# A change to a kernel

A Trainium2 kernel in Tile. Each change is traced through the code before it is run; then its result is given, and at the end why.

## The inputs

From the reference program:

~~~python
D_MODEL = 1024
BATCH = 1
SEQ = 256
DEPTH = 2
CTX_LEN = 256
GRID_W = 64
ATTN_HEADS = 8
ATTN_KV_HEADS = 2
HEAD_DIM = 64
WINDOW = 128
WBLOCK = 128
ROPE_THETA = 10000.0
HG_HEADS = 4
HG_DK = 128
HG_DV = 128
HG_CHUNK = 64
N_EXPERTS = 16
EXPERT_FF = 1024
CAPACITY_FACTOR = 2
N_MOD = 6
LN_EPS = 1e-6
DEEPNORM_ALPHA = (2 * DEPTH) ** 0.25
DEEPNORM_BETA = (8 * DEPTH) ** -0.25
ATTN_Q_DIM = ATTN_HEADS * HEAD_DIM
ATTN_KV_DIM = ATTN_KV_HEADS * HEAD_DIM
HG_K_DIM = HG_HEADS * HG_DK
HG_V_DIM = HG_HEADS * HG_DV
IN_SIZES = (ATTN_Q_DIM, ATTN_KV_DIM, ATTN_KV_DIM, HG_K_DIM, HG_K_DIM, HG_K_DIM, HG_V_DIM, HG_V_DIM, D_MODEL, D_MODEL)
IN_DIM = sum(IN_SIZES)
kernel_name = 'hybrid_swa_hgrn2_ecmoe_diffusion_block'
_drawn_inputs = setup_inputs
def setup_inputs(seed: int = 0) -> dict:
    key = jax.random.key(seed)
    ks = jax.random.split(key, 24)
    f32 = jnp.float32
    def nrm(k, shape, scale):
        return jax.random.normal(k, shape, f32) * scale
    D = D_MODEL
    return {
        'x': nrm(ks[0], (BATCH, SEQ, D), 1.0),
        'c': nrm(ks[1], (BATCH, D), 1.0),
        'ctx': nrm(ks[2], (BATCH, CTX_LEN, D), 1.0),
        'c_ctx': nrm(ks[3], (D,), 1.0),
        'w_mod': nrm(ks[4], (DEPTH, D, N_MOD * D), D ** -0.5),
        'b_mod': nrm(ks[5], (DEPTH, N_MOD * D), 0.02),
        'w_in': nrm(ks[6], (DEPTH, D, IN_DIM), D ** -0.5),
        'attn_sink': nrm(ks[7], (DEPTH, ATTN_HEADS), 1.0),
        'hgrn_lb_fw': nrm(ks[8], (DEPTH, HG_K_DIM), 0.5),
        'hgrn_lb_bw': nrm(ks[9], (DEPTH, HG_K_DIM), 0.5),
        'hgrn_norm_g': 1.0 + nrm(ks[10], (DEPTH, HG_V_DIM), 0.02),
        'w_branch_attn': nrm(ks[11], (DEPTH, ATTN_Q_DIM, D), DEEPNORM_BETA * ATTN_Q_DIM ** -0.5),
        'w_branch_hgrn': nrm(ks[12], (DEPTH, HG_V_DIM, D), DEEPNORM_BETA * HG_V_DIM ** -0.5),
        'w_out': nrm(ks[13], (DEPTH, D, D), DEEPNORM_BETA * D ** -0.5),
        'w_router': nrm(ks[14], (DEPTH, D, N_EXPERTS), D ** -0.5),
        'w_gate': nrm(ks[15], (DEPTH, N_EXPERTS, D, EXPERT_FF), D ** -0.5),
        'w_up': nrm(ks[16], (DEPTH, N_EXPERTS, D, EXPERT_FF), D ** -0.5),
        'w_down': nrm(ks[17], (DEPTH, N_EXPERTS, EXPERT_FF, D), DEEPNORM_BETA * EXPERT_FF ** -0.5),
        'ln_g': 1.0 + nrm(ks[18], (DEPTH, 2, D), 0.02),
        'ln_b': nrm(ks[19], (DEPTH, 2, D), 0.02),
    }
def setup_inputs(seed=0):
    import zlib
    import numpy as np
    out = dict(_drawn_inputs(seed))
    spreads = {}
    factors = {'ctx': 10.899,
     'b_mod': 4.84,
     'attn_sink': 48.417,
     'hgrn_lb_fw': 22.03,
     'hgrn_lb_bw': 8.0,
     'hgrn_norm_g': 34.956}
    for name, (base, spread) in spreads.items():
        noise = np.random.default_rng([zlib.crc32(name.encode()), seed]).standard_normal(out[name].shape)
        drawn = base * np.exp(spread * noise) if base else spread * noise
        out[name] = jnp.asarray(drawn.astype(out[name].dtype))
    for name, factor in factors.items():
        out[name] = (out[name] * factor).astype(out[name].dtype)
    return out
~~~

## The kernel

This version passes the check below. Parts that the changes do not touch are left out, as marked.

~~~python
import itertools
import math
from contextlib import ExitStack
import numpy as np
import concourse.bass as bass
import concourse.tile as tile
from concourse import mybir
from concourse._compat import with_exitstack
F32 = mybir.dt.float32
F32R = mybir.dt.float32r
I32 = mybir.dt.int32
AF = mybir.ActivationFunctionType
ALU = mybir.AluOpType
AX = mybir.AxisListType
PSUM = bass.MemoryType.PSUM
D = 1024
KT = D // 128
DEPTH = 2
HEADS = 8
DH = 64
NE = 16
CAP = 32
FF = 1024
HH = 4
IN_DIM = 5376
EPS = 1e-6
ALPHA = (2 * DEPTH) ** 0.25
O_QA, O_KA, O_VA, O_QH, O_ZF, O_ZB, O_IH, O_GH, O_GA, O_GB = (
    0, 512, 640, 768, 1280, 1792, 2304, 2816, 3328, 4352)
C_ID, C_ROT, C_COS, C_SIN, C_WM, C_TRI, C_ONE, C_IOTA, C_SEL, C_SUM, C_END = (
    0, 128, 256, 512, 768, 1024, 1152, 1280, 1312, 1408, 1424)
NEG = -1.0e30
PRI = 100
CH = 150
SPOTS = 24
LATE = (8, 4)
BURST = (1, 5)
WMP = 12
AHEAD = (2, 7)
EARLY = ((7,),(7,))
def _shape_tables():
    cst = np.zeros((128, C_END), np.float32)
    cst[:, C_ID:C_ID + 128] = np.eye(128)
    rot = np.zeros((128, 128), np.float32)
    for m in range(128):
        if m % 32 < 16:
            rot[m + 16, m] = -1.0
        else:
            rot[m - 16, m] = 1.0
    cst[:, C_ROT:C_ROT + 128] = rot
    t = np.arange(256)
    inv = (np.float32(10000.0) ** (-np.arange(16, dtype=np.float32) / np.float32(16))).astype(np.float32)
    for p in range(128):
        d = p % 64
        pos = (t // 64 if d < 32 else t % 64).astype(np.float32)
        ang = (pos * inv[d % 16]).astype(np.float32)
        cst[p, C_COS:C_COS + 256] = np.cos(ang)
        cst[p, C_SIN:C_SIN + 256] = np.sin(ang)
    p, j = np.arange(128)[:, None], np.arange(128)[None, :]
    cst[:, C_WM:C_WM + 128] = np.where(j <= p, 0.0, NEG)
    cst[:, C_WM + 128:C_WM + 256] = np.where(j >= p, 0.0, NEG)
    cst[:, C_TRI:C_TRI + 128] = (p < j)
    cst[:, C_ONE:C_ONE + 128] = 1.0
    cst[:, C_IOTA:C_IOTA + 32] = np.arange(1, 33)[None, :]
    msk = np.zeros((128, 6, 32), np.int32)
    s, u = (np.arange(128) % 32)[:, None], np.arange(32)[None, :]
    for i, m in enumerate((0, 1, 2, 4, 8, 16)):
        if m == 0:
            msk[:, i] = (s == u)
        else:
            msk[:, i] = ((s // (2 * m)) == (u // (2 * m))) & ((s // m) % 2 != (u // m) % 2)
    for j in range(3):
        cst[:, C_SEL + 32 * j:C_SEL + 32 * j + 32] = (np.arange(32) % 2 == j - 1) if j else 1.0
    for e in range(NE):
        cst[np.arange(128) % 32 == e, C_SUM + e] = 1.0
    return cst, msk.reshape(128, 6 * 32)
def _dram(t, offset, pattern):
    return bass.AP(tensor=t.tensor, offset=t.offset + offset, ap=pattern)
def _view(t, offset, pattern):
    return bass.AP(tensor=t.tensor, offset=t.offset + offset, ap=[list(t.ap[0])] + pattern)
def pairs(v, k):
    return v[:, 256 * (k // 2) + k % 2:256 * (k // 2) + 256:2]
class HL:
    def __init__(self, hi, lo):
        self.hi, self.lo = hi, lo
    def __getitem__(self, k):
        return HL(self.hi[k], self.lo[k])
@with_exitstack
def tile_kernel(ctx, tc, x, c, ctx_in, c_ctx, w_mod, b_mod, w_in, attn_sink, lb_fw, lb_bw, norm_g,
# ... lines 90 to 92 left out
    def pool(stack, name, bufs=1, **kw):
        return stack.enter_context(tc.tile_pool(name=name, bufs=bufs, reuse_waits="tile", **kw))
    P = pool(ctx, "P")
    T = pool(ctx, "T")
    PS = ctx.enter_context(tc.tile_pool(name="PS", bufs=1, space=PSUM))
    def ps(tag, bufs):
        return PS.tile([128, 512], F32, name=tag, tag=tag, bufs=bufs)
    def acc():
        return ps("acc", 2)
    def tr():
        return ps("tr", 1)
    def hsb():
        return ps("hs", 1)
    def ob():
        return ps("o", 1)
    def mdb():
        return ps("md", 1)
    turn = [0]
    def tr3():
        turn[0] += 1
        return (tr, hsb, mdb)[turn[0] % 3]()
    def scb():
        return ps("sc", 2)
    def t2(name, tag="t2", bufs=2):
        return T.tile([128, 512], F32, name=name, tag=tag, bufs=bufs)
    def te(name):
        return t2(name, "te", 2)
    def tp(name):
        return t2(name, "tp", 1)
    def in_order(chain, ins):
        if chain:
            tc.add_manual_dep(ins.ins, chain[0].ins.name,
                              mybir.DependencyInfo(mybir.DependencyClass.NoSync, mybir.DependencyReason.DATA),
                              reason="order")
        chain[:] = [ins]
    def mm3(p, a, b, start, stop, **kw):
        mm(p, a.hi, b.hi, start=start, stop=False, **kw)
        mm(p, a.hi, b.lo, start=False, stop=False, **kw)
        mm(p, a.lo, b.hi, start=False, stop=stop, **kw)
    first = []
# ... lines 133 to 135 left out
    cst = P.tile([128, C_END], F32, name="cst")
    in_order(first, nc.sync.dma_start(cst[:, :128], cst_d[:, :128]))
    ident = cst[:, C_ID:C_ID + 128]
    nhalf = P.tile([128, 8], F32, name="nhalf")
    nc.gpsimd.memset(nhalf, -0.5)
    neg = P.tile([128, 1], F32, name="neg")
# ... lines 142 to 144 left out
    ccol = P.tile([128, 16], F32, name="ccol")
    nc.vector.tensor_copy(ccol, pt[:, :16])
    scol = P.tile([128, KT, 32], F32, name="scol")
    nc.gpsimd.memset(scol, 0.0)
    sg = P.tile([128, 16], F32, name="sg")
# ... lines 150 to 152 left out
    msk = P.tile([128, 6, 32], I32, name="msk")
    nc.gpsimd.dma_start(msk.rearrange("p b c -> p (b c)"), msk_d)
    sink = P.tile([128, DEPTH, HEADS], F32, name="sink")
# ... lines 156 to 161 left out
    cols = P.tile([128, 24], F32, name="cols")
    nc.vector.tensor_copy(cols, pt[:, :24])
    ng = cols[:, 16:24]
    lbc = P.tile([128, 2, HH], F32, name="lbc")
    olb = P.tile([128, 2, HH], F32, name="olb")
    lt = P.tile([128, 4, 2, HH], F32, name="lt")
# ... lines 168 to 179 left out
    MT = {l: P.tile([128, 12, 4, 2], F32, name=f"modT{l}") for l in range(DEPTH)}
    BM = P.tile([128, DEPTH, 12, 4], F32, name="bmod")
# ... lines 182 to 194 left out
    def mod_cols(l, pm, a, q0, dq, ns):
        nc.vector.tensor_copy(a, pm[:, 0:256])
        pt = mdb()
        for m in range(2):
            nc.tensor.transpose(pt[:, 128 * m:128 * m + 128], pairs(a, m) if q0 in (6, 8) else a[:, 128 * m:128 * m + 128], ident)
        pv = pt[:, 0:256].rearrange("p (m q j r) -> p q j m r", m=2, q=2, j=2)
        for s in range(ns):
            for q in range(2):
                nc.vector.tensor_tensor(MT[l][:, q0 + dq * q, :, s].rearrange("p (j m) -> p j m", j=2), pv[:, q, :, :, s],
                                        BM[:, l, q0 + dq * q].rearrange("p (j m) -> p j m", j=2), op=ALU.add)
    def mod_first(M0, g):
        pm = mdb()
        for k in range(0, KT, 2):
            w = M0.tile([128, 2, 2, 256], F32, name="wmod", bufs=8)
            for a in range(2):
                in_order(first, nc.sync.dma_start(w[:, :, a], _dram(w_mod, k * 128 * 6 * D + a * D + 256 * g,
                                                                    [[6 * D, 128], [128 * 6 * D, 2], [1, 256]])))
            for kk in range(2):
                for j in range(4):
                    mm(pm[32 * j:32 * j + 32, 0:128], scol[:, k + kk, :], w[:, kk, j // 2, 128 * (j % 2):128 * (j % 2) + 128],
                       start=(k + kk == 0), stop=(k + kk == KT - 1))
        a = t2("row")[:, 0:128]
        nc.vector.tensor_copy(a, pm[:, 0:128])
        pt = mdb()
        nc.tensor.transpose(pt[:, 0:128], a, ident)
        pv = pt[:, 0:128].rearrange("p (q b r) -> p q b r", q=2, b=2)
        m = 2 * (g % 2)
        for s in range(2):
            nc.vector.tensor_tensor(MT[0][:, g // 2:4:2, m:m + 2, s], pv[:, :, :, s], BM[:, 0, g // 2:4:2, m:m + 2], op=ALU.add)
    def mod_steps(l, q0, ns):
        state = {}
        def load(k, md):
            w = md.tile([128, 1024], F32, name="wmod", tag="wmod", bufs=2)
            ins = nc.sync.dma_start(w, _dram(w_mod, l * D * 6 * D + k * 128 * 6 * D + 512 * q0, [[6 * D, 128], [1, 1024]]))
            if first:
                in_order(first[:], ins)
            state[k] = w
        def work(k, md):
            if k == 0:
                state["p"] = mdb()
            pm, w = state["p"], state.pop(k)
            for j in range(4):
                mm(pm[32 * j:32 * j + 32, 0:256], scol[:, k, :], w[:, 256 * j:256 * j + 256],
                   start=(k == 0), stop=(k == KT - 1))
            if k < KT - 1:
                return
            mod_cols(l, pm, md.tile([128, 256], F32, name="mrow", tag="mrow", bufs=1), q0, 1, ns)
        return [(lambda md, k=k: load(k, md), lambda md, k=k: work(k, md)) for k in range(KT)]
    def mcol(l, sec, k, s):
        return MT[l][:, 2 * sec + k // 4, k % 4, s:s + 1]
    def bcast_rows(l, sec, dst, S, after=()):
        for s in range(S):
            for h in range(2):
                p = tr3()
                for m in range(4):
                    ins = nc.tensor.transpose(p[:, 128 * m:128 * m + 128],
                                              MT[l][:, 2 * sec + h, m, s:s + 1].to_broadcast([128, 128]), ident)
                    if after:
                        in_order(list(after), ins)
                nc.scalar.copy(dst[:, s, 512 * h:512 * h + 512], p)
    pows = []
    def ln_stats(src, n, seq=None):
        st = T.tile([128, 2, 6], F32, name="st", tag="st" + n, bufs=2)
        mv = T.tile([128, 3], F32, name="mv", tag="mv" + n, bufs=3)
        for h in range(2):
            ins = nc.vector.bn_stats(st[:, h], src[:, 512 * h:512 * h + 512])
            if seq is not None:
                in_order(seq, ins)
        return ln_scale(st, mv, seq)
    def ln_scale(st, mv, seq=None):
        ins = nc.vector.bn_aggr(mv[:, 0:2], st)
        if seq is not None:
            in_order(seq, ins)
        ins = nc.vector.tensor_scalar(mv[:, 2:3], mv[:, 1:2], EPS, None, op0=ALU.add)
        if seq is not None:
            in_order(seq, ins)
        pows.append(nc.gpsimd.tensor_tensor(mv[:, 2:3], mv[:, 2:3], nhalf[:, 0:1], op=ALU.pow))
        return mv[:, 0:1], mv[:, 2:3]
    def ln_plain(dst, src, act=False, both=False, seq=None):
        mu, r = ln_stats(src, "p", seq)
        if both:
            nc.vector.tensor_scalar(dst[:, 0:512], src[:, 0:512], mu, r, op0=ALU.subtract, op1=ALU.mult)
            dst, src = dst[:, 512:], src[:, 512:]
        if act:
            m = T.tile([128, 1], F32, name="mr", tag="mr", bufs=2)
            nc.gpsimd.tensor_tensor(m, mu, r, op=ALU.mult)
            pows.append(nc.gpsimd.tensor_tensor(m, m, neg, op=ALU.mult))
            nc.scalar.activation(dst, src, AF.Identity, bias=m, scale=r)
        else:
            nc.vector.tensor_scalar(dst, src, mu, r, op0=ALU.subtract, op1=ALU.mult)
    def ln_params(l, i, dst, after=None):
        for d, src in zip(dst, (ln_g, ln_b)):
            if after:
                in_order(after, nc.sync.dma_start(d, _dram(src, (2 * l + i) * D, [[0, 128], [1, D]])))
            else:
                nc.gpsimd.dma_start(d, _dram(src, (2 * l + i) * D, [[0, 128], [1, D]]))
    def ln_affine(dst, src, lnp, share=False):
        mu, r = ln_stats(src, "a")
        nc.vector.scalar_tensor_tensor(dst, src, mu, lnp[0], op0=ALU.subtract, op1=ALU.mult)
        if share:
            nc.scalar.mul(dst, dst, r)
            nc.gpsimd.tensor_add(dst, dst, lnp[1])
        else:
            nc.vector.scalar_tensor_tensor(dst, dst, r, lnp[1], op0=ALU.mult, op1=ALU.add)
    def transposed(xh, s, k, sink_fn, p):
        for j in range(2):
            for i in range(2):
                nc.tensor.transpose(p[:, 256 * j + 128 * i:256 * j + 128 * i + 128],
                                    xh(2 * s + i)[:, 128 * (k + j):128 * (k + j) + 128], ident)
        for j in range(2):
            sink_fn(k + j, p[:, 256 * j:256 * j + 256], j)
    def modulate(eng, o, i, l, sec_sh, sec_sc, k, s):
        if eng:
            nc.vector.tensor_scalar(o, i, mcol(l, sec_sc, k, s), mcol(l, sec_sh, k, s), op0=ALU.mult, op1=ALU.add)
        else:
            nc.scalar.activation(o, i, AF.Identity, bias=mcol(l, sec_sh, k, s), scale=mcol(l, sec_sc, k, s))
    def to_uT(l, uT, xh, streams, banks=None, ks=range(0, KT, 2)):
        for k in ks:
            for s in streams:
                u = te("u")
                def sink_fn(kk, p, j):
                    modulate(j, u[:, 256 * j:256 * j + 256], p, l, 0, 1, kk, s)
                transposed(xh, s, k, sink_fn, banks[(k // 2 + 2 * s) % 4]() if banks else (tr, hsb, scb, scb, ob, acc)[(k + s) % 6]())
                d = uT[:, k:k + 2, 256 * s:256 * s + 256]
                uv = u.rearrange("p (a b) -> p a b", a=2)
                cast[:] = [nc.scalar.copy(d.hi, uv)]
                sub = nc.vector.tensor_sub(d.lo, uv, d.hi)
        return sub
    XX = []
    ready = []
    cast = []
    sX, sZ = ExitStack(), ExitStack()
    def new_X():
        for i, v in enumerate((x, ctx_in)):
            XP = pool(sX if i else ctx, f"X{i}", side="right")
            xt = XP.tile([128, 2, D], F32, name=f"X{i}")
            nc.gpsimd.dma_start(xt, _dram(v, 0, [[D, 128], [128 * D, 2], [1, D]]))
            XX.extend(xt[:, j, :] for j in range(2))
        return XX
    def xh_first(s0):
        L = pool(s0, "L0")
        xh0 = L.tile([128, 4, D], F32, name="xh0")
        for t in range(4):
            xi = L.tile([128, D], F32, name="xi", bufs=4)
            nc.scalar.dma_start(xi, (x if t < 2 else ctx_in)[0, 128 * (t % 2):128 * (t % 2) + 128, :])
            ln_plain(xh0[:, t, :], xi)
        return lambda t: xh0[:, t, :]
    def front(l, fillers, X=None, finish=None):
        last = l == DEPTH - 1
        S = 1 if last else 2
        NT = 2 * S
        TQ = 128 * NT
        wbase = l * D * IN_DIM
        st = ExitStack()
        HLp = pool(st, f"HL{l}")
        RW = pool(st, f"RW{l}")
        WM = pool(st, f"WM{l}")
        sU, sC = ExitStack(), ExitStack()
        def raw(name):
            return RW.tile([128, 2048], F32, name=name, tag="raw", bufs=3 if last else 2)
# ... lines 355 to 360 left out
        def filler(f):
            if f:
                f[0](WM)
                behind.append(f[1])
            if len(behind) > 0 or not f and behind:
                behind.pop(0)(WM)
        def fill():
            todo[0] += 1
            for _ in range(BURST[1] if last and todo[0] == BURST[0] else 0):
                filler(fillers.pop(0))
                todo[1] += 1
            while fillers and todo[1] * SPOTS < (todo[0] - 2) * nfill:
                filler(fillers.pop(0))
                todo[1] += 1
        H = pool(st, f"H{l}")
        U = pool(sU, f"U{l}")
        attnT = H.tile([128, 4, TQ], F32, name="attnT", tag="attnT")
        hgT = H.tile([128, 4, TQ], F32, name="hgT")
        qT = H.tile([128, 4, TQ], F32, name="qT", tag="qT")
        uT = HL(*(U.tile([128, KT, 512], F32R, name="uT" + n) for n in "hl"))
        def split(w, k, Z=None, busy=None, held=None):
            n = w.shape[1]
            hi = (Z or HLp).tile([128, 2048], F32R, name="wh", tag="wh", bufs=2)[:, :n]
            lo = (Z or HLp).tile([128, 2048], F32R, name="wl", tag="wl", bufs=2)[:, :n]
            for i in range(2):
                r = slice(n // 2 * i, n // 2 * i + n // 2)
                ins = nc.scalar.copy(hi[:, r], w[:, r])
                if held:
                    in_order([held], ins)
            busy = busy or ((nc.vector, None), (nc.gpsimd, None))
            n //= len(busy)
            for i, (eng, after) in enumerate(busy):
                r = slice(n * i, n * i + n)
                ins = eng.tensor_sub(lo[:, r], w[:, r], hi[:, r])
                if after:
                    in_order([after], ins)
            return HL(*(v.rearrange("p (k n) -> p k n", k=k) for v in (hi, lo)))
        def cols_tile(*segs, busy=None, held=None):
            fill()
            w = raw("win")
            wv = w.rearrange("p (k n) -> p k n", k=KT)
            o = 0
            for off, n in segs:
                ins = nc.sync.dma_start(wv[:, :, o:o + n], _dram(w_in, wbase + off, [[IN_DIM, 128], [128 * IN_DIM, KT], [1, n]]))
                in_order(first if l == 0 and not chained else first[:], ins)
                o += n
            return split(w, KT, None, busy, held)
        def fm(w, j, n, p=None, ks=range(KT)):
            p = acc() if p is None else p
            for k in ks:
                mm3(p[:, :n], w[:, k, 128 * j:128 * j + 128], uT[:, k, 0:n], k == 0, k == KT - 1)
            return p
        def hg_q(h, w, j, p=None):
            p = p or fm(w, j, TQ)
            q = C.tile([128, TQ], F32, name="qraw", bufs=2)
            sgt = t2("sgt")
            nc.scalar.activation(sgt[:, :TQ], p[:, :TQ], AF.Sigmoid)
            nc.vector.tensor_mul(q, p[:, :TQ], sgt[:, :TQ])
            return q
        def hg_z(h, d, w, j, K, F, p=None):
            p = p or fm(w, j, 512)
            nc.scalar.activation(F[:, d], p, AF.Sigmoid)
            nc.scalar.activation(K[:, d], p, AF.Sigmoid, scale=-1.0)
            if l > 0:
                dd = 1 - d
                nc.vector.tensor_scalar(F[:, d], F[:, d], olb[:, dd, h:h + 1], lbc[:, dd, h:h + 1],
                                        op0=ALU.mult, op1=ALU.add)
                nc.vector.tensor_scalar(K[:, d], K[:, d], olb[:, dd, h:h + 1], None, op0=ALU.mult)
        def hg_chain(h, q, K, F):
            Q = C.tile([128, 2, TQ], F32, name="Q")
            Dg = C.tile([128, NT, 32], F32, name="Dg")
            AT = C.tile([128, NT, 128], F32, name="AT", bufs=2)
            A1 = C.tile([128, S, 2, 128], F32, name="A1")
            A2 = C.tile([128, 2, 256], F32, name="A2")
            def mask(i):
                return msk[:, i, None, :].to_broadcast([128, NT, 32])
            def sums(Pr, sel, p, start, stop):
                pr = Pr.rearrange("p (t b u) -> p b t u", b=4, u=32)
                for b in range(4):
                    mm(p[32 * b:32 * b + 32, 0:32 * NT].rearrange("p (t u) -> p t u", u=32),
                       cst[:, C_SEL + 32 * sel:C_SEL + 32 * sel + 32], pr[:, b], start=start, stop=stop)
            def take(i, p):
                pv = p[:, :32 * NT].rearrange("p (t u) -> p t u", u=32)
                if i == 0:
                    nc.vector.tensor_tensor(Dg, pv, mask(0), op=ALU.mult)
                else:
                    nc.vector.copy_predicated(Dg, mask(i), pv)
# ... lines 448 to 455 left out
            def update(m):
                f, nf = Fm[0], 512 // m
                if m < 128:
# ... lines 459 to 463 left out
                    fn = C.tile([128, 2, nf // 2], F32, name=f"F{2 * m}")
# ... lines 465 to 485 left out
            for i, m in ((3, 4), (4, 8), (5, 16)):
                KM = tp("KM")[:, :TQ]
# ... lines 488 to 540 left out
        def hg_out(h, A, ihv):
# ... lines 542 to 552 left out
            hg = C.tile([128, TQ], F32, name="hg")
            nc.scalar.activation(hg, p[:, :TQ], AF.Square)
            r = T.tile([128, 4], F32, name="hr", tag="hr", bufs=2)[:, :NT]
# ... lines 556 to 564 left out
        def rope(dst, praw):
            qr = t2("qr")
            nc.scalar.copy(qr[:, 0:256], praw)
            p = tr()
            mm(p[:, :256], cst[:, C_ROT:C_ROT + 128], qr[:, 0:256], start=True, stop=True)
            nc.vector.tensor_tensor(qr[:, 256:512], p[:, :256], cst[:, C_SIN:C_SIN + 256], op=ALU.mult)
            nc.gpsimd.tensor_mul(qr[:, 0:256], qr[:, 0:256], cst[:, C_COS:C_COS + 256])
            nc.vector.tensor_add(dst, qr[:, 0:256], qr[:, 256:512])
        def attention(s, i2, qT, kT, va):
# ... lines 574 to 578 left out
            for g in range(2):
                eT = C.tile([128, 4, 4, 128], F32, name="eT")
                for i in range(4):
# ... lines 582 to 589 left out
                    v4 = T.tile([128, 6], F32, name="v4", tag="v4", bufs=4)
# ... lines 591 to 612 left out
        def chains():
            nonlocal C, kT, va, ihv
            C = pool(sC, f"C{l}")
            kT = C.tile([128, 4, 512], F32, name="kT")
            va = C.tile([128, 4, 128], F32, name="va")
            ihv = C.tile([128, 4, 512], F32, name="ihv")
        def blk_gate(h, w, j, p=None):
            p = p or fm(w, j, TQ)
            nc.scalar.activation(hgT[:, h, :], p[:, :TQ], AF.Sigmoid)
            nc.vector.tensor_mul(hgT[:, h, :], hgT[:, h, :], p[:, :TQ])
        def blk_ka(w, j):
            p = fm(w, j, 512)
            kr = t2("kr")
            rope(kr[:, 0:256], p[:, 0:256])
            nc.scalar.copy(kr[:, 256:512], p[:, 256:512])
            for g in range(2):
                for h in range(2):
                    (nc.scalar.copy if h else nc.vector.tensor_copy)(kT[64 * h:64 * h + 64, 2 * g + h, :],
                                                                     kr[64 * g:64 * g + 64, :])
        def blk_va(w, j):
            p = fm(w, j, 512)
            vr = t2("vr")
            nc.scalar.copy(vr, p)
            pt = tr()
            for t in range(4):
                nc.tensor.transpose(pt[:, 128 * t:128 * t + 128], vr[:, 128 * t:128 * t + 128], ident)
            nc.vector.tensor_copy(va.rearrange("p a b -> p (a b)"), pt)
        def blk_qa(i, w, j):
            p = fm(w, j, TQ)
            rope(qT[:, i, 0:256], p[:, 0:256])
            if S == 2:
                nc.scalar.copy(qT[:, i, 256:512], p[:, 256:512])
        def blk_ih(j, w):
            for t in range(4):
                p = acc()
                for k in range(KT):
                    mm3(p[:, :256], uT[:, k, 128 * t:128 * t + 128], w[:, k, :], k == 0, k == KT - 1)
                nc.scalar.copy(ihv[:, t, 256 * j:256 * j + 256], p[:, :256])
        def head_w(h, i=None):
            if i is None:
                return [head_w(h, i) for i in range(2)]
            if i:
                return cols_tile((O_ZB + 128 * h, 128), (O_GH + 128 * h, 128))
            return cols_tile((O_QH + 128 * h, 128), (O_ZF + 128 * h, 128))
        def head_in(h, ps=None):
            K = C.tile([128, 2, 512], F32, name="K", bufs=2)
            F = C.tile([128, 2, 512], F32, name="F", bufs=2)
            w = None if ps else head_w(h, 0)
            q = hg_q(h, w, 0, ps and ps[0])
            hg_z(h, 1, w, 1, K, F, ps and ps[1])
            w = None if ps else head_w(h, 1)
            hg_z(h, 0, w, 0, K, F, ps and ps[2])
            with tc.high_priority(offset=CH):
                A = hg_chain(h, q, K, F)
            blk_gate(h, w, 1, ps and ps[3])
            return A
        def kv_in():
            nc.gpsimd.memset(kT[64:128, 0:4:2, :], 0.0)
            nc.gpsimd.memset(kT[0:64, 1:4:2, :], 0.0)
            w = cols_tile((O_KA, 256))
            blk_ka(w, 0)
            blk_va(w, 1)
        def q_in(i):
            w = cols_tile((O_QA + 256 * i, 256), busy=marks[i] if marks else None, held=held[i] if held else None)
            for j in range(2):
                blk_qa(2 * i + j, w, j)
        def ih_in(i):
            blk_ih(i, cols_tile((O_IH + 256 * i, 256)))
        marks, held = [], []
        def second(s):
            if s:
                t = X[2:4]
                for i in range(2):
                    finish(s, i)
                    ln_plain(t[i], X[2 * s + i], True, i == 1)
                to_uT(l, uT, lambda i: t[i - 2 * s], (s,))
                ready[:] = []
                sZ.close()
                sX.close()
                chains()
                return
            t = [v.rearrange("p a b -> p (a b)") for v in (attnT, hgT)]
            seq, p, m = [], [], T.tile([128, 2], F32, name="mr2", tag="mr2")
            def shift(i, mu, r):
                in_order(seq, nc.vector.scalar_tensor_tensor(m[:, i:i + 1], mu, -1.0, r, op0=ALU.mult, op1=ALU.mult))
            finish(0, 0, None, seq)
            for part in range(3):
                finish(0, 0, part, seq)
            mu, r = ln_stats(X[0], "p", seq)
            p.append(pows[-1])
            finish(0, 1, 0, seq)
            shift(0, mu, r)
            a = nc.scalar.activation(t[0], X[0], AF.Identity, bias=m[:, 0:1], scale=r)
            finish(0, 1, 1, seq)
            finish(0, 1, 2, seq)
            mu, r = ln_stats(X[1], "p", seq)
            p.append(pows[-1])
            shift(1, mu, r)
            nc.scalar.activation(t[1][:, 512:], X[1][:, 512:], AF.Identity, bias=m[:, 1:2], scale=r)
            in_order(seq, nc.vector.tensor_scalar(t[1][:, :512], X[1][:, :512], mu, r, op0=ALU.subtract, op1=ALU.mult))
            chain = to_uT(l, uT, lambda i: t[i], (0,), (scb, ob, scb, acc))
            ready[:] = [chain]
            marks.extend(([(nc.gpsimd, p[0])] * 3 + [(nc.gpsimd, p[1])], [(nc.vector, chain)] * 2))
            held.extend((None, a))
        sgs = {}
        def gate(b, n2):
            w = cols_tile(((O_GA, O_GB)[b] + 128 * n2, 256))
            for j in range(2):
                p = fm(w, j, TQ)
                v = H.tile([128, TQ], F32, name="sgs", tag="sgs", bufs=2 * ahead)
                nc.scalar.activation(v, p[:, :TQ], AF.Sigmoid)
                sgs[b, n2 + j] = v
        order = [(b, n2) for n2 in range(0, KT, 2) for b in range(2)]
        pending = list(order)
        def next_gate():
            gate(*pending.pop(0))
        att = lambda s, i: attention(s, i, qT, kT, va) if s < S else None
        A = {}
        if last:
            second(0)
            q_in(0)
            q_in(1)
# ... lines 735 to 751 left out
        else:
            with ExitStack() as s0:
                xh0 = xh_first(s0)
                M0 = pool(s0, "M0")
                segs = ((O_QH, O_ZF), (O_ZB, O_GH))
                ws0, rw0 = [], []
                for i in range(2):
                    fill()
                    rw0.append(raw("win").rearrange("p (k n) -> p k n", k=KT))
                    ws0.append(HL(*(HLp.tile([128, 2048], F32R, name="w" + n, tag="w" + n, bufs=2).rearrange(
                        "p (k n) -> p k n", k=KT) for n in "hl")))
                def first_w(g):
                    ks = slice(2 * g, 2 * g + 2)
                    for i in range(2):
                        for j in range(2):
                            in_order(first, nc.sync.dma_start(rw0[i][:, ks, 128 * j:128 * j + 128], _dram(
                                w_in, wbase + 256 * g * IN_DIM + segs[i][j], [[IN_DIM, 128], [128 * IN_DIM, 2], [1, 128]])))
                    for i in range(2):
                        in_order(cast, nc.scalar.copy(ws0[i].hi[:, ks], rw0[i][:, ks]))
                        (nc.gpsimd if i else nc.vector).tensor_sub(ws0[i].lo[:, ks], rw0[i][:, ks], ws0[i].hi[:, ks])
                for g in range(5):
                    if g < 4:
                        mod_first(M0, g)
                        to_uT(l, uT, xh0, range(2), (scb, ob, scb, scb), (2 * g,))
                        first_w(g)
                    if g == 0:
                        ps0 = [acc(), acc(), hsb(), tr()]
                    if g == 3:
                        chained.append(1)
                    for i in range(4 if g else 0):
                        fm(ws0[i // 2], i % 2, TQ, ps0[i], range(2 * g - 2, 2 * g))
                in_order(first, nc.sync.dma_start(cst[:, 128:], cst_d[:, 128:]))
            chains()
            A[0] = head_in(0, ps0)
# ... lines 786 to 805 left out
        X = X or new_X()
        TG = TQ // 2
        yin = {}
        for g in (1, 0):
            Y = pool(sR, f"Y{g}{l}", side="right")
            yin[g] = HL(*(Y.tile([128, KT, TG], F32R, name="yin" + n) for n in "hl"))
        sG = ExitStack()
        G = pool(sG, f"G{l}", side="right")
        ah = []
        for b, src in enumerate((attnT, hgT)):
            v = HL(G.tile([128, 4, TQ], F32R, name=f"ah{b}h"),
                   H.tile([128, 4, TQ], F32R, name=f"ah{b}l", tag=("qT", "attnT")[b]))
# ... lines 818 to 843 left out
        def out_w(h, kh):
            w = raw("wo")
            nc.sync.dma_start(w.rearrange("p (k n) -> p k n", k=4),
                              _dram(w_out, l * D * D + 512 * kh * D + 512 * h, [[D, 128], [128 * D, 4], [1, 512]]))
            wo[h, kh] = split(w, 4, None if h else WO)
        for i, bn in enumerate(order):
            if 0 < i <= len(order) - ahead:
                next_gate()
                if i == len(order) - ahead:
                    sU.close()
                    WO = pool(st, f"WO{l}")
# ... lines 855 to 882 left out
    def moe(l, X, M, slots):
        last = l == DEPTH - 1
        S = 1 if last else 2
        NT = 2 * S
        loads = []
        def eload(src, e):
            ts = []
            for h in range(4):
                w = next(slots)()
                w = w.rearrange("p (k n) -> p k n", k=2)
                in_order(loads, nc.sync.dma_start(w, _dram(src, (l * NE + e) * D * FF + 256 * h * FF, [[2 * FF, 128], [FF, 2], [1, FF]])))
                ts.append(w)
            return ts
        def eload_cols(src, e):
            ts = []
            for h in range(4):
                w = next(slots)().rearrange("p (k n) -> p k n", k=KT)
                for i in range(2):
                    in_order(loads, nc.sync.dma_start(w[:, i::2], _dram(src, (l * NE + e) * D * FF + i * FF + 256 * h,
                                                                        [[2 * FF, 128], [256 * FF, KT // 2], [1, 256]])))
                ts.append(w)
            return ts
        def wrow(ts, k):
            return ts[k // 2][:, k % 2]
# ... lines 907 to 913 left out
        bcol = T.tile([128, 2], F32, name="bcol", tag="bcol")
# ... lines 915 to 923 left out
        def route(s):
            pb = hsb if s else tr
            pl = pb()
            aff = T.tile([128, 2, NE], F32, name="aff", tag="aff", bufs=2)
            wk = t2("wk")[:NE, :]
            afT, wk = wk[:, 0:256], wk[:, 256:512]
            for i in range(2):
# ... lines 931 to 945 left out
                r4 = T.tile([128, 4], F32, name="r4", tag="r4", bufs=2)
# ... lines 947 to 953 left out
            mx = T.tile([NE, 8], F32, name="mx", tag="mx", bufs=2)
# ... lines 955 to 965 left out
            mk = T.tile([128, 2, NE], F32, name="mk", tag="mk", bufs=2)
            return aff, mk, pt[:, :2 * NE].rearrange("p (i e) -> p i e", i=2)
        OHs = {}
        def onehot(gi, s):
            if s == 0:
                OHs[gi % 2] = (M.get("OH") or late["OH"]) if gi % 2 else OH
            mk = rt[s][1 if gi else 2]
            nc.vector.tensor_tensor(OHs[gi % 2][:, 2 * s:2 * s + 2], iota,
                                    mk[:, :, 4 * gi:4 * gi + 4, None].to_broadcast([128, 2, 4, CAP]), op=ALU.is_equal)
            if gi == 0:
                nc.vector.tensor_copy(*rt[s][1:])
        def weights(gi, s):
            OW = t2("OW")[:, :256].rearrange("p (i e c) -> p i e c", i=2, c=CAP)
# ... lines 979 to 984 left out
            if gi == 3 and s == 0:
# ... lines 986 to 994 left out
                o4s.append(o4)
        def gather(gi, s, after=()):
            for k4 in range(0, KT, 4):
                p = tr3() if gi else (ob, acc)[k4 // 4]()
# ... lines 999 to 1009 left out
        for s in range(S):
            with tc.high_priority(offset=PRI):
                rt.append(route(s))
        OH = tp("OH")[:, :256 * S].rearrange("p (t e c) -> p t e c", e=4, c=CAP)
        for s in range(S):
# ... lines 1015 to 1017 left out
        def combine(gi, s):
            for t in range(2 * s, 2 * s + 2):
                for hh in range(2):
                    hs = slice(512 * hh, 512 * hh + 512)
                    p = tr3() if gi < 3 else (scb, hsb)[hh]()
                    mm(p, M["oT"][:, s, 128 * (t % 2):128 * (t % 2) + 128], Y[:, s, hs], start=True, stop=True)
                    if gi == 0:
                        ins = nc.vector.scalar_tensor_tensor(X[t][:, hs], X[t][:, hs], ALPHA, p, op0=ALU.mult, op1=ALU.add)
                    else:
                        ins = nc.vector.tensor_add(X[t][:, hs], X[t][:, hs], p)
                    if ready:
                        in_order(list(ready), ins)
        end, stats = [], []
        def end_begin():
            for t in range(2):
                for hh in range(2):
                    hs = slice(512 * hh, 512 * hh + 512)
                    p = (tr, hsb, mdb, scb)[2 * t + hh]()
                    mm(p, ident, X[t][:, hs], start=True, stop=False, skip_group_check=True)
                    mm(p, M["oT"][:96, 0, 128 * t:128 * t + 128], Y[:96, 0, hs], start=False, stop=False, skip_group_check=True)
                    end.append(p)
                stats.append((T.tile([128, 4, 6], F32, name="st", tag="st4", bufs=2), T.tile([128, 3], F32, name="mv", tag="mva", bufs=3)))
        def end_products(c, py, hT, w, Yc):
            cs = slice(256 * (c % 2), 256 * (c % 2) + 256)
            for kt in range(KT):
                j, m = kt // NB, kt % NB
                r = MW * (kt % G)
                mm(py[r:r + MW, cs], hT[:, 128 * m + MW * j:128 * m + MW * j + MW], w[:, kt], start=(kt < G), stop=(kt >= KT - G))
            nc.vector.tensor_tensor(Yc, py[:, cs], g2[:, 256 * c:256 * c + 256], op=ALU.mult)
        def end_first(c, Yc):
            cs = slice(256 * (c % 2), 256 * (c % 2) + 256)
            for t in range(2):
                p = end[2 * t + c // 2]
                mm(p[:, cs], o4s[0][:, 128 * t:128 * t + 128], Yc, start=False, stop=True, skip_group_check=True)
            for t in range(2):
                nc.vector.bn_stats(stats[t][0][:, c], end[2 * t + c // 2][:, cs])
        def end_second(c, Yc):
            v = Y[96:128, 1, 256 * c:256 * c + 256]
            nc.gpsimd.tensor_copy(v, Yc[32:64])
            nc.gpsimd.tensor_add(v, v, Yc[96:128])
        G = 2 if S == 2 else 4
        MW = 128 // G
        NW = FF // G
        NB = NW // 128
        for gi in range(4):
# ... lines 1063 to 1131 left out
        ln_params(l, 1, lnp, loads)
        def finish(s, i, part=None, seq=None):
            t = 2 * s + i
            if s:
                if i == 0:
                    combine(3, s)
                ln_affine(X[t], X[t], lnp)
            elif part is None:
                stats[:] = [ln_scale(*v, seq) for v in stats]
            elif part < 2:
                hs = slice(512 * part, 512 * part + 512)
                in_order(seq, nc.vector.scalar_tensor_tensor(X[t][:, hs], end[2 * t + part], stats[t][0], lnp[0][:, hs],
                                                             op0=ALU.subtract, op1=ALU.mult))
            else:
                in_order(seq, nc.vector.scalar_tensor_tensor(X[t], X[t], stats[t][1], lnp[1], op0=ALU.mult, op1=ALU.add))
        def finish_out():
            sc = [ln_scale(*v) for v in stats]
            m = T.tile([128, 1], F32, name="mr", tag="mr", bufs=2)
# ... lines 1150 to 1170 left out
    X, sR, st = front(0, fillers)
    sR.close()
    st.close()
    def moe_pools(l, st, S, zones, right=()):
        M, slots, once = {}, [], []
# ... lines 1176 to 1178 left out
        for z, names in enumerate((right,) + zones if right else zones):
            Z = pool(sZ, f"ZR{l}", side="right") if names is right else pool(st, f"Z{l}{z}")
            for n in names:
                if isinstance(n, int):
                    for i in range(n):
                        w = 2304 if z == 2 + (right != ()) else 2048
                        slots.append(lambda Z=Z, i=i, w=w: Z.tile([128, w], F32, name=f"w{i}", tag=f"w{i}")[:, :2048])
                elif n not in shapes:
                    once.append(lambda Z=Z, n=n: Z.tile([128, 2048], F32, name="w" + n, tag=n))
                    parts.append((n, lambda Z=Z, n=n: Z.tile([128, 2048], F32, name=n, tag=n)))
                else:
                    M[n] = Z.tile([128] + shapes[n], F32, name=n, tag=n)
                    if n == ("xh" if l else "xs"):
                        M["lnp"] = lambda Z=Z, n=n: (lambda v: (v[:, 0], v[:, 1]))(Z.tile([128, 2, D], F32, name="lnp", tag=n))
# ... lines 1193 to 1213 left out
    X, sR, st = front(1, sum((mod_steps(1, q0, 1) for q0 in (4, 6, 8, 10)), []), XX, finish)
# ... lines 1215 to 1220 left out
_INS = ['x', 'c', 'ctx', 'c_ctx', 'w_mod', 'b_mod', 'w_in', 'attn_sink', 'hgrn_lb_fw', 'hgrn_lb_bw',
        'hgrn_norm_g', 'w_branch_attn', 'w_branch_hgrn', 'w_out', 'w_router', 'w_gate', 'w_up', 'w_down',
        'ln_g', 'ln_b']
_OUTS = [((1, 256, 1024), 'float32')]
def kernel(**inputs):
# ... lines 1226 to 1233 left out
    cst, msk = _shape_tables()
    named += [("cst", cst), ("msk", msk)]
    for name, a in named:
        arrays[f"in_{name}_dram"] = a
        args.append(nc.dram_tensor(f"in_{name}_dram", a.shape, _mybir.dt.from_np(a.dtype), kind="ExternalInput").ap())
    for i, (shape, dtype) in enumerate(_OUTS):
        dt = _mybir.dt.from_np(_np.dtype(dtype))
        args.append(nc.dram_tensor(f"out_{i}_dram", shape, dt, kind="ExternalOutput").ap())
# ... lines 1242 to 1247 left out
~~~

## The check

Each version is built for the chip and then run in the instruction-level simulator with its race detector on. The run must end, and the outputs must be finite and agree with the reference within bounds. A version can fail by a data race, a semaphore race, a deadlock, NaN or inf, wrong values, a read of memory that it has not written, or a refusal by the build. The simulator fills memory that was never written with NaN and refuses most reads of bytes that still belong to an earlier tile. Tile gives a tile its slot at its first write; tiles of one tag take their slots in the order in which the code first writes them, while other ready work may be reordered; a deadlock over slots is found when the kernel is built. The race detector takes semaphore waits and drains, with what follows from them, as order. Queue order serves between TensorE's matmuls and transposes, except in the row-tile case below; on another engine it does not order a compute instruction's write after an earlier compute instruction's read, whatever the distance. It also counts as data races, when nothing orders them, two engines on one PSUM bank and 32-partition quadrant, reads included; two matmuls from different row tiles of one tiling mode into one bank and quadrant; and two Pool instructions in which different Q7 cores both read or both write the same 16 partitions, the cores being counted from each operand's start partition. A wait on an engine's compute instruction covers its earlier compute instructions. Most reads of SBUF or PSUM bytes last written under another tensor's name are refused, padding included.

## Change 1, to the kernel above

~~~diff
--- before.py
+++ after.py
@@ -27,8 +27,8 @@
 ALPHA = (2 * DEPTH) ** 0.25
 O_QA, O_KA, O_VA, O_QH, O_ZF, O_ZB, O_IH, O_GH, O_GA, O_GB = (
     0, 512, 640, 768, 1280, 1792, 2304, 2816, 3328, 4352)
-C_ID, C_ROT, C_COS, C_SIN, C_WM, C_TRI, C_ONE, C_IOTA, C_SEL, C_SUM, C_END = (
-    0, 128, 256, 512, 768, 1024, 1152, 1280, 1312, 1408, 1424)
+C_ID, C_ROT, C_COS, C_SIN, C_WM, C_IOTA, C_SEL, C_SUM, C_END = (
+    0, 128, 256, 512, 768, 1024, 1056, 1152, 1168)
 NEG = -1.0e30
 PRI = 100
 CH = 150
@@ -59,8 +59,6 @@
     p, j = np.arange(128)[:, None], np.arange(128)[None, :]
     cst[:, C_WM:C_WM + 128] = np.where(j <= p, 0.0, NEG)
     cst[:, C_WM + 128:C_WM + 256] = np.where(j >= p, 0.0, NEG)
-    cst[:, C_TRI:C_TRI + 128] = (p < j)
-    cst[:, C_ONE:C_ONE + 128] = 1.0
     cst[:, C_IOTA:C_IOTA + 32] = np.arange(1, 33)[None, :]
     msk = np.zeros((128, 6, 32), np.int32)
     s, u = (np.arange(128) % 32)[:, None], np.arange(32)[None, :]
@@ -205,7 +203,7 @@
     def mod_first(M0, g):
         pm = mdb()
         for k in range(0, KT, 2):
-            w = M0.tile([128, 2, 2, 256], F32, name="wmod", bufs=8)
+            w = M0.tile([128, 2, 2, 256], F32, name="wmod", bufs=6)
             for a in range(2):
                 in_order(first, nc.sync.dma_start(w[:, :, a], _dram(w_mod, k * 128 * 6 * D + a * D + 256 * g,
                                                                     [[6 * D, 128], [128 * 6 * D, 2], [1, 256]])))
@@ -378,24 +376,16 @@
         hgT = H.tile([128, 4, TQ], F32, name="hgT")
         qT = H.tile([128, 4, TQ], F32, name="qT", tag="qT")
         uT = HL(*(U.tile([128, KT, 512], F32R, name="uT" + n) for n in "hl"))
-        def split(w, k, Z=None, busy=None, held=None):
+        def split(w, k, Z=None):
             n = w.shape[1]
             hi = (Z or HLp).tile([128, 2048], F32R, name="wh", tag="wh", bufs=2)[:, :n]
             lo = (Z or HLp).tile([128, 2048], F32R, name="wl", tag="wl", bufs=2)[:, :n]
-            for i in range(2):
+            for i, eng in enumerate((nc.vector, nc.gpsimd)):
                 r = slice(n // 2 * i, n // 2 * i + n // 2)
-                ins = nc.scalar.copy(hi[:, r], w[:, r])
-                if held:
-                    in_order([held], ins)
-            busy = busy or ((nc.vector, None), (nc.gpsimd, None))
-            n //= len(busy)
-            for i, (eng, after) in enumerate(busy):
-                r = slice(n * i, n * i + n)
-                ins = eng.tensor_sub(lo[:, r], w[:, r], hi[:, r])
-                if after:
-                    in_order([after], ins)
+                nc.scalar.copy(hi[:, r], w[:, r])
+                eng.tensor_sub(lo[:, r], w[:, r], hi[:, r])
             return HL(*(v.rearrange("p (k n) -> p k n", k=k) for v in (hi, lo)))
-        def cols_tile(*segs, busy=None, held=None):
+        def cols_tile(*segs):
             fill()
             w = raw("win")
             wv = w.rearrange("p (k n) -> p k n", k=KT)
@@ -404,7 +394,7 @@
                 ins = nc.sync.dma_start(wv[:, :, o:o + n], _dram(w_in, wbase + off, [[IN_DIM, 128], [128 * IN_DIM, KT], [1, n]]))
                 in_order(first if l == 0 and not chained else first[:], ins)
                 o += n
-            return split(w, KT, None, busy, held)
+            return split(w, KT)
         def fm(w, j, n, p=None, ks=range(KT)):
             p = acc() if p is None else p
             for k in ks:
@@ -637,8 +627,8 @@
             for t in range(4):
                 nc.tensor.transpose(pt[:, 128 * t:128 * t + 128], vr[:, 128 * t:128 * t + 128], ident)
             nc.vector.tensor_copy(va.rearrange("p a b -> p (a b)"), pt)
-        def blk_qa(i, w, j):
-            p = fm(w, j, TQ)
+        def blk_qa(i, w, j, p=None):
+            p = p or fm(w, j, TQ)
             rope(qT[:, i, 0:256], p[:, 0:256])
             if S == 2:
                 nc.scalar.copy(qT[:, i, 256:512], p[:, 256:512])
@@ -673,12 +663,11 @@
             blk_ka(w, 0)
             blk_va(w, 1)
         def q_in(i):
-            w = cols_tile((O_QA + 256 * i, 256), busy=marks[i] if marks else None, held=held[i] if held else None)
+            w = cols_tile((O_QA + 256 * i, 256))
             for j in range(2):
                 blk_qa(2 * i + j, w, j)
         def ih_in(i):
             blk_ih(i, cols_tile((O_IH + 256 * i, 256)))
-        marks, held = [], []
         def second(s):
             if s:
                 t = X[2:4]
@@ -692,28 +681,63 @@
                 chains()
                 return
             t = [v.rearrange("p a b -> p (a b)") for v in (attnT, hgT)]
-            seq, p, m = [], [], T.tile([128, 2], F32, name="mr2", tag="mr2")
+            m = T.tile([128, 2], F32, name="mr2", tag="mr2", bufs=1)
+            raws, ws = [], []
+            for i in range(2):
+                w = raw("win").rearrange("p (k n) -> p k n", k=KT)
+                in_order(first[:], nc.sync.dma_start(w, _dram(w_in, wbase + O_QA + 256 * i, [[IN_DIM, 128], [128 * IN_DIM, KT], [1, 256]])))
+                raws.append(w)
+                ws.append(HL(*(HLp.tile([128, 2048], F32R, name="w" + n, tag="w" + n, bufs=2).rearrange(
+                    "p (k n) -> p k n", k=KT) for n in "hl")))
+            seq, pool_seq, act_seq = [], [], []
+            def high(i, h):
+                ks = slice(4 * h, 4 * h + 4)
+                in_order(act_seq, nc.scalar.copy(ws[i].hi[:, ks], raws[i][:, ks]))
+            def low(i, c, eng, chain):
+                ks = slice(2 * c, 2 * c + 2)
+                in_order(chain, eng.tensor_sub(ws[i].lo[:, ks], raws[i][:, ks], ws[i].hi[:, ks]))
             def shift(i, mu, r):
-                in_order(seq, nc.vector.scalar_tensor_tensor(m[:, i:i + 1], mu, -1.0, r, op0=ALU.mult, op1=ALU.mult))
+                in_order(seq, nc.vector.tensor_scalar(m[:, i:i + 1], mu, -1.0, r, op0=ALU.mult, op1=ALU.mult))
             finish(0, 0, None, seq)
+            for ins in pows[-2:]:
+                in_order(pool_seq, ins)
+            high(0, 0)
+            low(0, 0, nc.gpsimd, pool_seq)
             for part in range(3):
                 finish(0, 0, part, seq)
             mu, r = ln_stats(X[0], "p", seq)
-            p.append(pows[-1])
+            in_order(pool_seq, pows[-1])
+            low(0, 1, nc.gpsimd, pool_seq)
             finish(0, 1, 0, seq)
             shift(0, mu, r)
-            a = nc.scalar.activation(t[0], X[0], AF.Identity, bias=m[:, 0:1], scale=r)
+            in_order(act_seq, nc.scalar.activation(t[0], X[0], AF.Identity, bias=m[:, 0:1], scale=r))
+            high(1, 0)
+            low(1, 0, nc.gpsimd, pool_seq)
             finish(0, 1, 1, seq)
+            fill()
+            fill()
             finish(0, 1, 2, seq)
             mu, r = ln_stats(X[1], "p", seq)
-            p.append(pows[-1])
+            in_order(pool_seq, pows[-1])
+            high(0, 1)
+            high(1, 1)
             shift(1, mu, r)
-            nc.scalar.activation(t[1][:, 512:], X[1][:, 512:], AF.Identity, bias=m[:, 1:2], scale=r)
+            in_order(act_seq, nc.scalar.activation(t[1][:, 512:], X[1][:, 512:], AF.Identity, bias=m[:, 1:2], scale=r))
             in_order(seq, nc.vector.tensor_scalar(t[1][:, :512], X[1][:, :512], mu, r, op0=ALU.subtract, op1=ALU.mult))
-            chain = to_uT(l, uT, lambda i: t[i], (0,), (scb, ob, scb, acc))
+            low(1, 1, nc.gpsimd, pool_seq)
+            low(0, 2, nc.gpsimd, pool_seq)
+            low(1, 2, nc.gpsimd, pool_seq)
+            chain = to_uT(l, uT, lambda i: t[i], (0,), (scb, ob, scb, ob))
             ready[:] = [chain]
-            marks.extend(([(nc.gpsimd, p[0])] * 3 + [(nc.gpsimd, p[1])], [(nc.vector, chain)] * 2))
-            held.extend((None, a))
+            seq = [chain]
+            low(0, 3, nc.vector, seq)
+            low(1, 3, nc.vector, seq)
+            ps = [acc(), acc(), hsb(), tr()]
+            for k in range(0, KT, 2):
+                for j in range(4):
+                    fm(ws[j // 2], j % 2, TQ, ps[j], (k, k + 1))
+            for j in (3, 0, 1, 2):
+                blk_qa(j, None, 0, ps[j])
         sgs = {}
         def gate(b, n2):
             w = cols_tile(((O_GA, O_GB)[b] + 128 * n2, 256))
@@ -730,8 +754,6 @@
         A = {}
         if last:
             second(0)
-            q_in(0)
-            q_in(1)
             next_gate()
             next_gate()
             second(1)
@@ -754,21 +776,22 @@
                 xh0 = xh_first(s0)
                 M0 = pool(s0, "M0")
                 segs = ((O_QH, O_ZF), (O_ZB, O_GH))
-                ws0, rw0 = [], []
+                ws0 = []
                 for i in range(2):
                     fill()
-                    rw0.append(raw("win").rearrange("p (k n) -> p k n", k=KT))
                     ws0.append(HL(*(HLp.tile([128, 2048], F32R, name="w" + n, tag="w" + n, bufs=2).rearrange(
                         "p (k n) -> p k n", k=KT) for n in "hl")))
                 def first_w(g):
-                    ks = slice(2 * g, 2 * g + 2)
+                    ks, rw = slice(2 * g, 2 * g + 2), []
                     for i in range(2):
+                        w = M0.tile([128, 2, 256], F32, name="wfirst", bufs=4)
                         for j in range(2):
-                            in_order(first, nc.sync.dma_start(rw0[i][:, ks, 128 * j:128 * j + 128], _dram(
+                            in_order(first, nc.sync.dma_start(w[:, :, 128 * j:128 * j + 128], _dram(
                                 w_in, wbase + 256 * g * IN_DIM + segs[i][j], [[IN_DIM, 128], [128 * IN_DIM, 2], [1, 128]])))
-                    for i in range(2):
-                        in_order(cast, nc.scalar.copy(ws0[i].hi[:, ks], rw0[i][:, ks]))
-                        (nc.gpsimd if i else nc.vector).tensor_sub(ws0[i].lo[:, ks], rw0[i][:, ks], ws0[i].hi[:, ks])
+                        rw.append(w)
+                    for i, w in enumerate(rw):
+                        in_order(cast, nc.scalar.copy(ws0[i].hi[:, ks], w))
+                        (nc.gpsimd if i else nc.vector).tensor_sub(ws0[i].lo[:, ks], w, ws0[i].hi[:, ks])
                 for g in range(5):
                     if g < 4:
                         mod_first(M0, g)
@@ -1019,7 +1042,7 @@
             for t in range(2 * s, 2 * s + 2):
                 for hh in range(2):
                     hs = slice(512 * hh, 512 * hh + 512)
-                    p = tr3() if gi < 3 else (scb, hsb)[hh]()
+                    p = tr3() if gi < 3 else scb()
                     mm(p, M["oT"][:, s, 128 * (t % 2):128 * (t % 2) + 128], Y[:, s, hs], start=True, stop=True)
                     if gi == 0:
                         ins = nc.vector.scalar_tensor_tensor(X[t][:, hs], X[t][:, hs], ALPHA, p, op0=ALU.mult, op1=ALU.add)
~~~

### Trace

1. Hunks in diff order.
 - `C_TRI` and `C_ONE` go, and the later offsets shift; `cst` is 1168 columns.
 - The two fills of those columns go.
 - `wmod` in `mod_first` has 6 slots, not 8.
 - `split` and `cols_tile` lose `busy`/`held`.
 - `blk_qa` takes a ready bank `p`.
 - `q_in`, `marks` and `held` are simplified.
 - `second(0)` loads two `raw` tiles, converts them in pieces on three chains, calls `fill()` twice, transposes through `scb, ob, scb, ob`, and runs the four q projections in `acc, acc, hsb, tr`.
 - The two `q_in` calls go.
 - `first_w` loads into `wfirst` tiles of M0.
 - `combine(3, ·)` uses `scb` only.

2. Constants. C_WM spans 768..1024, C_IOTA 1024..1056, C_SEL 3×32 = 96 to 1152, C_SUM 16 to 1168 = C_END, so there is no overlap. No printed line reads the removed names; `route` and the setup lines are partly left out, so their use there cannot be settled. The tile shrinks by 1 KiB per partition.

3. M0 space. A `wmod` tile is 2·2·256·4 = 4 KiB: 32 KiB before, 24 KiB now. `wfirst` is 2·256·4 = 2 KiB times 4 = 8 KiB. The sum is 32 KiB again, so the pool does not grow.

4. Can 6 slots of `wmod` and 4 of `wfirst` lock against the `first` chain of DMAs? For g = 0, `wmod` takes slots 0–3 and `wfirst` 0, 1. For g = 1, `wmod` takes 4, 5, 0, 1; slot 0 needs only g = 0's k = 0 matmuls, whose DMA is earlier in the chain. For g = 2, `wfirst` takes 0, 1 again, needing g = 0's casts and subtractions. Those casts follow `cast[:] = [nc.scalar.copy(d.hi, uv)]` of g = 0, which needs g = 0's modulation columns, loaded earlier still. For g = 3 the same holds one trip later. Every wait points backwards in the chain.

5. Are all `wfirst` bytes written? `j` = 0, 1 fills columns 0:128 and 128:256 of both k rows, and the copy reads `[128, 2, 256]` into `ws0[i].hi[:, ks]` of that shape. The tile is complete before its read, and RAW edges come from Tile.

6. `split` on `[128, 2048]`: half 0 is copied and then subtracted on VectorE, half 1 on GpSimd. Each subtraction reads exactly the half just copied, so `lo` is whole.

7. Coverage in `second(0)`. `high(i, h)` writes k 4h..4h+3; `low(i, c, …)` reads k 2c, 2c+1.
 - Trace order: high(0,0), low(0,0), low(0,1), high(1,0), low(1,0), high(0,1), high(1,1), low(1,1), low(0,2), low(1,2), then low(0,3), low(1,3).
 - Each `low` follows its `high`: low(0,2) reads k 4, 5 after high(0,1); low(1,2) after high(1,1).
 - All eight pieces of `lo` and all four of `hi` appear, so the projections read no unwritten byte.

8. Can the three chains form a cycle?
 - ScalarE: high(0,0), t[0], high(1,0), high(0,1), high(1,1), half of t[1].
 - Pool: two end pows, low(0,0), pow of X[0], low(0,1), low(1,0), pow of X[1], low(1,1), low(0,2), low(1,2).
 - t[0] needs `shift(0)`, thus the pow of X[0], which sits after low(0,0), which needs only high(0,0).
 - low(1,0) needs high(1,0), after t[0]: that needs only an earlier Pool entry.
 - The pow of X[1] precedes the t[1] activation that needs it, and waits for nothing later.
 - `seq` on VectorE has `shift(1)` after X[1]'s statistics; no Pool entry ahead of that pow needs `shift(1)`.
 Edges all run forward in trace order, so there is no cycle.

9. `shift` is now `tensor_scalar(m, mu, -1.0, r, mult, mult)`, giving −mu·r, as the old form did. One operand is an immediate and one a [P,1] pointer; the Trainium skill on VectorE allows either kind of scalar. mu and r are columns of one `mv` tile on the same partitions.

10. Do the early `fill()` calls meet a held `md` bank? `end` holds tr, hsb, mdb and scb. `end[2]`, the mdb bank, is last read in `finish(0, 1, 0)`, traced before the fills. The first fill's burst of 5 runs works k = 0..4 and leaves `state["p"]` open until k = 7. The printed code between uses sc, o, acc, hs and tr, never md, until later gates call `fill()`. The number of fills is unchanged: two removed in `q_in`, two added. The second fill adds nothing, since (2 − 2)·nfill = 0.

11. PSUM in the projections. `ps = [acc(), acc(), hsb(), tr()]` are four banks, each with one open group: start at k = 0, stop at k = 7, TQ = 256 columns. The Trainium skill on PSUM says a `first_mm` clears its whole bank in the written quadrants; here no two groups share a bank. The transposes take sc and o, so they do not need acc.

12. `rope` asks for `tr()` while `ps[3]` sits in the single tr slot: does it lock? The order is `(3, 0, 1, 2)`. For j = 3, `nc.scalar.copy(qr[:, 0:256], praw)` is the bank's only reader, since S = 1 skips the second copy; it precedes the rotation matmul, so the slot frees. Trips 0, 1 and 2 each release tr by the sine product and cosine add. The order in the tuple is what closes this.

13. Raw and weight slots. The last layer's raw has 3 slots; two are taken here and the first gate takes the third. The second gate waits for `raws[0]`, freed by low(0,3), which follows `chain`. The gate's wh/wl wait for the projections, and its acc for blk_qa(0) and blk_qa(1); all are earlier in code.

14. `combine(3, 1)` writes four `scb` tiles through 2 slots. Each is released by its own VectorE add, ordered after `chain`. The earlier `end[3]` was read in `finish(0, 1, 1)`. This drains. The local name `ps` shadows the function only inside `second`, where acc, hsb and tr are separate closures.

15. Forecast. The riskiest new access is the tr bank shared by `ps[3]` and `rope`; taking j = 3 first, with the copy to `qr`, closes it. The next is the piecewise `lo`, closed by step 7. No fault stands in the printed lines; what remains is the hidden use of removed constants and hidden pool layout. The version is expected to pass.

Verdict before the run: it passes the check (chance of passing: 84 in 100).

### Result

The version passed the check. It also gave the right result on a Trainium2 chip.

## Why change 1 passed

A near version deadlocked:

~~~text
DeadlockException: Deadlock detected!
Tile tr_6882 (needed by I-6883, InstMatmult from kernel.py::561) is waiting for a slot of tag 'tr' (without tag= or offset=, a tile's tag is its name) of pool 'PS' (bufs=1); all of that tag's slots are held by tr_6783.
Tile qr_6894 (needed by I-6895, InstTensorCopy from kernel.py::559) is waiting for a slot of tag 't2' of pool 'T' (bufs=2); all of that tag's slots are held by qr_6880, qr_6887.
Tile hs_7086 (needed by I-7087, InstMatmult from kernel.py::302) is waiting for a slot of tag 'hs' (without tag= or offset=, a tile's tag is its name) of pool 'PS' (bufs=1); all of that tag's slots are held by hs_6782.
[cut]
~~~

From that version to this one:

~~~diff
--- before.py
+++ after.py
@@ -28,6 +28,6 @@
 O_QA, O_KA, O_VA, O_QH, O_ZF, O_ZB, O_IH, O_GH, O_GA, O_GB = (
     0, 512, 640, 768, 1280, 1792, 2304, 2816, 3328, 4352)
-C_ID, C_ROT, C_COS, C_SIN, C_WM, C_TRI, C_ONE, C_IOTA, C_SEL, C_SUM, C_END = (
-    0, 128, 256, 512, 768, 1024, 1152, 1280, 1312, 1408, 1424)
+C_ID, C_ROT, C_COS, C_SIN, C_WM, C_IOTA, C_SEL, C_SUM, C_END = (
+    0, 128, 256, 512, 768, 1024, 1056, 1152, 1168)
 NEG = -1.0e30
 PRI = 100
@@ -60,6 +60,4 @@
     cst[:, C_WM:C_WM + 128] = np.where(j <= p, 0.0, NEG)
     cst[:, C_WM + 128:C_WM + 256] = np.where(j >= p, 0.0, NEG)
-    cst[:, C_TRI:C_TRI + 128] = (p < j)
-    cst[:, C_ONE:C_ONE + 128] = 1.0
     cst[:, C_IOTA:C_IOTA + 32] = np.arange(1, 33)[None, :]
     msk = np.zeros((128, 6, 32), np.int32)
@@ -739,5 +737,5 @@
                 for j in range(4):
                     fm(ws[j // 2], j % 2, TQ, ps[j], (k, k + 1))
-            for j in range(4):
+            for j in (3, 0, 1, 2):
                 blk_qa(j, None, 0, ps[j])
         sgs = {}
~~~

It holds because the projection that sits in the single `tr` bank is drained first. `ps = [acc(), acc(), hsb(), tr()]` fills four banks, and `blk_qa` calls `rope`, which asks for `p = tr()` with `bufs=1`. In `for j in (3, 0, 1, 2):` the first call copies `ps[3]` out by `nc.scalar.copy(qr[:, 0:256], praw)`. With `S` equal to 1 the second copy is skipped, so that is the bank's only reader, and the slot frees before the rotation matmul needs it.

The near version ran `for j in range(4):`. There `rope` for j = 0 needs a new `tr` tile while `ps[3]` still holds the slot, and `ps[3]` would be read only at j = 3. The message says this: `tr_6882` waits for the slot held by `tr_6783`, which is `ps[3]`: the names `hs_6782` and `tr_6783` are consecutive, as in `hsb(), tr()`, and the 96 numbers between `tr_6783` and `qr_6880` are the 4·8·3 projection matmuls. The later `qr_6894`, of j = 2, finds both `t2` slots held by `qr_6880` and `qr_6887`, whose rotation matmuls lack a `tr` slot; the `qr` of j = 3 comes after it, so `ps[3]` is never copied out, and that closes the cycle. `hs_7086` waits on `hs_6782`, which is `ps[2]` and is read only at j = 2; that wait follows from the cycle.

The rule comes from the message and the code: a tile of a tag with one slot cannot start until the earlier tile's last reader has run. The constants hunks do not touch `tr`.

The trace in hindsight. Step 12 decided it: it found the `tr` bank shared by `ps[3]` and `rope`, and closed it with the tuple's order, which is exactly what the near version lacked.

Step 12 has one false detail, "by the sine product and cosine add": the sine product is the only reader of rope's `tr` tile, and the cosine product and the final add do not read it. Its conclusion stands. Step 10 holds in the printed lines: the two removed `q_in` calls match the two added `fill()` calls, and no printed line of that stretch calls `mdb` or `tr3()`.

Step 2 rested on left-out lines for the removed constants, and step 15 on the hidden pool layout; the pass settles both.

To carry over. When a single-slot PSUM tag holds a result that is consumed by a helper which itself allocates that tag, check that the helper's first call drains that very bank before asking for the next one.
